# A change to a kernel

A Trainium2 kernel in raw Bass. Each change is traced through the code before it is run; then its result is given, and at the end why.

## The inputs

From the reference program:

~~~python
D_MODEL = 1024
BATCH = 1
SEQ = 1024
DEPTH = 1
EPS = 1e-6
POOL_WINDOWS = (2, 4, 8, 16)
POOL_GROUP = D_MODEL // 8
POOL_WIDTH = len(POOL_WINDOWS) * POOL_GROUP
DIL_PAIRS = ((128, 1), (512, 4), (2048, 16))
DIL_HEADS_PER_GROUP = 4
DIL_HEADS = len(DIL_PAIRS) * DIL_HEADS_PER_GROUP
DIL_HEAD_DIM = 64
DIL_QKV_WIDTH = DIL_HEADS * DIL_HEAD_DIM
DIL_OUT_WIDTH = DIL_HEADS_PER_GROUP * DIL_HEAD_DIM
REL_BUCKETS = 32
REL_MAX_DIST = 2048
SB_HEADS = 4
SB_HEAD_DIM = 128
SB_WIDTH = SB_HEADS * SB_HEAD_DIM
SB_BLOCK = 128
S5_WIDTH = D_MODEL // 2
S5_CH = 16
S5_GROUPS = S5_WIDTH // S5_CH
S5_STATE = 64
FFN_HIDDEN = ((8 * D_MODEL + 3 * 256 - 1) // (3 * 256)) * 256
N_BRANCHES = 4
IN_WIDTH = POOL_WIDTH + 3 * DIL_QKV_WIDTH + 3 * SB_WIDTH + S5_WIDTH
BRANCH_WIDTHS = (POOL_WIDTH, DIL_OUT_WIDTH, SB_WIDTH, S5_WIDTH)
BRANCH_WIDTH = sum(BRANCH_WIDTHS)
DN_HEAD_DIM = 128
DN_WIDTH = D_MODEL // 2
DN_HEADS = DN_WIDTH // DN_HEAD_DIM
SHORT_CONV = 4
GLA_VAL_DIM = 128
def setup_inputs(seed=0):
    out = dict(first_inputs(seed))
    for name, value in second_inputs(seed + 1).items():
        if name != "x":
            out[name + "_2"] = value
    return out
def setup_inputs(seed=0):
    import zlib
    import numpy as np
    out = dict(_drawn_inputs(seed))
    spreads = {}
    factors = {'pool_scale': 3.018,
     's5_a_re': 200.0,
     's5_a_im': 62.72,
     's5_log_dt': 64.0,
     's5_b_re': 64.0,
     's5_b_im': 64.0,
     's5_c_re': 64.0,
     's5_c_im': 64.0,
     'ffn_norm_g': 2.955}
    for name, (base, spread) in spreads.items():
        noise = np.random.default_rng([zlib.crc32(name.encode()), seed]).standard_normal(out[name].shape)
        drawn = base * np.exp(spread * noise) if base else spread * noise
        out[name] = jnp.asarray(drawn.astype(out[name].dtype))
    for name, factor in factors.items():
        out[name] = (out[name] * factor).astype(out[name].dtype)
    return out
~~~

## The kernel

This version passes the check below. Parts that the changes do not touch are left out, as marked.

~~~python
import math
import numpy as np
import concourse.bass as bass
from concourse import mybir
from concourse.alu_op_type import AluOpType as ALU
F32 = mybir.dt.float32
F32R = mybir.dt.float32r
I32 = mybir.dt.int32
ACT = mybir.ActivationFunctionType
AXX = mybir.AxisListType.X
T = 1024
NEG = -1.0e30
# ... lines 13 to 33 left out
def shape_constants():
# ... lines 35 to 49 left out
    cnt = np.zeros((128, 4, 16), np.float32)
# ... lines 51 to 76 left out
class Lane:
    def __init__(self, sem):
        self.sem, self.n = sem, 0
    def next(self):
        self.n += 16
        return self.sem, self.n
class Noted:
    def activation(self, *a, **k):
        return lambda e: e.activation(*a, **k)
    def affine_select(self, *a, **k):
        return lambda e: e.affine_select(*a, **k)
    def copy(self, *a, **k):
        return lambda e: e.copy(*a, **k)
    def dma_start(self, *a, **k):
        return lambda e: e.dma_start(*a, **k)
    def matmul(self, *a, **k):
        return lambda e: e.matmul(*a, **k)
    def memset(self, *a, **k):
        return lambda e: e.memset(*a, **k)
    def mul(self, *a, **k):
        return lambda e: e.mul(*a, **k)
# ... lines 98 to 103 left out
    def tensor_copy(self, *a, **k):
        return lambda e: e.tensor_copy(*a, **k)
    def tensor_reduce(self, *a, **k):
        return lambda e: e.tensor_reduce(*a, **k)
    def tensor_scalar(self, *a, **k):
        return lambda e: e.tensor_scalar(*a, **k)
    def tensor_tensor(self, *a, **k):
        return lambda e: e.tensor_tensor(*a, **k)
# ... lines 112 to 116 left out
class Queue:
    def __init__(self, name, sem):
        self.name, self.sem, self.ops, self.extra, self.last = name, sem, [], [], None
    def op(self, fn, *waits):
        t = Tok(self)
        flat = points(self.extra) + points(waits)
        self.extra = []
        call = fn(NOTED) if fn is not None else None
        self.ops.append((t, flat, call, None))
        self.last = t
        return t
# ... lines 128 to 130 left out
        tt, w, f, _ = self.ops.pop()
        self.ops.append((tt, w, f, sem))
        return t
    def mark(self):
        for _, waits, _, _ in self.ops:
            for w in waits:
                w.sig = True
    def number(self):
        n = 0
        for t, _, _, dsem in self.ops:
            if dsem is None and t.sig:
                n += 1
                t.sem, t.val = self.sem, n
    def emit(self, eng):
        seen = {}
        for t, waits, fn, dsem in self.ops:
# ... lines 147 to 158 left out
            if dsem is not None:
# ... lines 160 to 164 left out
        self.ap, self.free = ap, []
class Rot:
    def __init__(self, aps):
        self.bufs, self.n = [a if isinstance(a, Buf) else Buf(a) for a in aps], 0
    def take(self):
        b = self.bufs[self.n % len(self.bufs)]
        self.n += 1
        return b
def weight_plan():
    plan = []
    def tiles(name, fts, kt, k0=0):
        for ft in fts:
            plan.append((name, ft, k0, kt))
    def merge(b, kt):
        for ft in range(8):
            plan.append(("w_gate", b * 8 + ft, 0, 8))
            plan.append((f"w_br{b}", ft, 0, kt))
    tiles("w_in", range(34, 38), 8)
    tiles("w_glu", [x for i in range(4) for x in (i, i + 4)], 4)
    merge(3, 4)
    tiles("w_in", range(0, 4), 8)
    merge(0, 4)
    for g in range(3):
# ... lines 188 to 194 stand in the diff
    for n in FFN_CUT:
        tiles("w_up", [x for i in range(k0, k0 + n) for x in (i, i + 22)], 8)
        tiles("w_down", range(8), n, k0)
        k0 += n
    tiles("w_in2", [28], 8)
# ... lines 200 to 206 left out
    k0 = 0
# ... lines 208 to 212 left out
def build(nc, A, out, scr, spill, bsc, dump=None):
    from contextlib import ExitStack
    ctx = ExitStack()
    with ctx:
# ... lines 217 to 221 left out
        top = [(nc.sbuf_base + 63) // 64 * 64]
        high = [0]
        names = [0]
        def sb(shape, dt=F32):
            n = 4
            for s in shape[1:]:
                n *= s
            names[0] += 1
            h = nc.alloc_sbuf_tensor_at(f"t{names[0]}", list(shape), dt, offset=top[0])
            top[0] += (n + 63) // 64 * 64
            high[0] = max(high[0], top[0])
            return h[tuple(slice(None) for _ in shape)]
# ... lines 234 to 239 left out
        def dma(q, o, i, *waits, lane=None):
            sem, val = lane.next() if lane else (new_sem(), 16)
# ... lines 242 to 250 stand in the diff
            return toks
        def probe(name, ap, *waits):
            if dump is not None and name in dump:
                t = dma(sp, dump[name], ap, *waits)
                dumps.append(t)
                open_dma.append(t)
        V = sb([128, NV])
        v_tok = dma(sp, V, A["vecs"])
        def vec(name, i=0, n=1):
            a = VCOLS[name][0]
            return V[:, a + i:a + i + n]
# ... lines 262 to 278 left out
        RAW, SPL, AHEAD = 3, 3, 2
# ... lines 280 to 285 left out
        w_dma, w_ready, w_at = {}, {}, [0, 0, 0]
        def w_load(i):
            name, ft, k0, kt = plan[i]
            s = i % RAW
            src = A[name][ft, :, k0:k0 + kt, :]
            w_dma[i] = sp.dma(raw_sem[s], 16 * (i // RAW + 1), lambda e: e.dma_start(raws[s][:, 0:kt, :], src), raw_free[s])
        def w_split(i):
            name, ft, k0, kt = plan[i]
            s, r = i % SPL, i % RAW
            if i == 0:
                for n in range(RAW):
                    w_load(n)
            a = act.op(lambda e: e.copy(whis[s][:, 0:kt, :], raws[r][:, 0:kt, :]), w_dma[i], spl_free[s])
            d = dve.op(lambda e: e.tensor_tensor(wlos[s][:, 0:kt, :], raws[r][:, 0:kt, :],
                                                 whis[s][:, 0:kt, :].bitcast(F32), ALU.subtract), a, w_dma[i], spl_free[s])
            raw_free[r] = [a, d]
            if i + RAW < len(plan):
                w_load(i + RAW)
            w_ready[i] = [a, d]
        def w_next(name, ft, k0=0):
            i = w_at[2]
            assert plan[i][:3] == (name, ft, k0), (plan[i], name, ft, k0)
            w_at[2] += 1
            while w_at[1] <= min(i + AHEAD, len(plan) - 1):
                w_split(w_at[1])
                w_at[1] += 1
# ... lines 312 to 318 stand in the diff
            b = mmps.take()
            ps = b.ap
            t = None
            for k in range(kt):
                hi, lo, rdy = xs[k]
                steps = [(whis, hi), (whis, lo), (wlos, hi)]
                for n, (w, x) in enumerate(steps):
                    for h in range(2):
                        def f(e, w=w, x=x, h=h, k=k, n=n):
# ... lines 328 to 336 stand in the diff
            return [a, d]
        def ones_sum(tiles, ps, free):
            t, n = None, len(tiles)
            out_t = []
            for k, (x, r) in enumerate(tiles):
# ... lines 342 to 346 left out
        def inv_root(src, n, dst, *waits):
            act.op(lambda e: e.preload_act_table_set("natural_log_exp_and_others"))
            a = act.op(lambda e: e.activation(dst, src, ACT.Ln, scale=1.0 / n, bias=epsc), e_tok, *waits)
# ... lines 350 to 355 left out
                    state["last"] = dve.op(lambda e: e.tensor_tensor(acc, acc, tmps[i], ALU.add), a, state["last"])
# ... lines 357 to 373 left out
                        state["last"] = dve.op(lambda e: e.tensor_scalar(acc, x, col, None, ALU.mult), rdy, free, v_tok)
                    else:
                        state["last"] = dve.op(lambda e: e.scalar_tensor_tensor(acc, x, col, acc, ALU.mult, ALU.add), rdy, state["last"])
# ... lines 377 to 380 left out
                    state["last"] = dve.op(lambda e: e.tensor_tensor(acc, x0, x, ALU.add), r0, rdy, free)
                else:
                    state["last"] = dve.op(lambda e: e.tensor_tensor(acc, acc, x, ALU.add), rdy, state["last"])
                return state["last"]
            return add
        def split_scaled(dst, src, col, *waits):
            a = act.op(lambda e: e.activation(dst[0], src, ACT.Identity, scale=col), *waits)
            d = dve.op(lambda e: e.scalar_tensor_tensor(dst[1], src, col, dst[0].bitcast(F32), ALU.mult, ALU.subtract), a, *waits)
            return [a, d]
        def mean_square_inv(tiles, n, tmp, dst, ps_buf, dst_free=None):
# ... lines 391 to 393 left out
            for k, (x, r) in enumerate(tiles):
                b = tmp.take()
                a = act.op(lambda e, b=b, x=x: e.activation(b.ap, x, ACT.Square), r, b.free)
                for h in range(2):
                    t = pe.op(lambda e, b=b, h=h, k=k: e.matmul(ps[:, h * 512:(h + 1) * 512], ones, b.ap[:, h * 512:(h + 1) * 512],
                                                                start=(k == 0), stop=(k == len(tiles) - 1)), a, ps_buf.free if k == 0 else None, o_tok)
                b.free = [t]
            a, x = inv_root(ps, n, dst, t, dst_free)
            ps_buf.free = [a]
            return x
# ... lines 404 to 409 stand in the diff
                d = dve.op(lambda e, b=b, k=k: e.scalar_tensor_tensor(b.ap, X[:, k, :], vec(gname, k), rstd, ALU.mult, ALU.mult),
                           r, b.free, v_tok)
                rr = split((dst[0][:, k, :], dst[1][:, k, :]), b.ap, d)
                b.free = rr
                res.append(rr)
            return res
        def centred(X, sums, mu, tmp, rstd, col=None, first=None):
# ... lines 417 to 453 left out
        XH = (sb([128, 8, T], F32R), sb([128, 8, T], F32R))
        base_x = top[0]
        def bias_rows():
# ... lines 457 to 469 left out
            bs_t = dma(sp, bsc, brow, wr)
            return bs_t
        def s5_prepare():
            keep0 = top[0]
            top[0] = base_x + 16 * 4 * T
            u_at = top[0]
            U = sb([128, 4, T])
            sgl_at = top[0]
            BC = sb([128, 4, 16, 16])
            bct = dma(sp, BC.rearrange("p a b c -> p a (b c)"), A["s5bc"])
            cpos = sb([128, 128])
# ... lines 481 to 486 stand in the diff
                return last[0]
            def ts(o, i, s1, s2, op0, op1=None):
                if s2 is None:
                    return d(lambda e: e.tensor_scalar(o, i, s1, None, op0))
                return d(lambda e: e.tensor_scalar(o, i, s1, s2, op0, op1))
            def tt(o, a, b, op):
                return d(lambda e: e.tensor_tensor(o, a, b, op))
            def stt(o, a, s, b, op0, op1):
# ... lines 495 to 511 left out
            dt_, mag, th, t1, t2, t3, co, si, cr, ci, tau, t4, nr, ni = W
# ... lines 513 to 520 left out
            c3 = 2 * math.pi - c1 - c2
            stt(th, t1, -c1, th, ALU.mult, ALU.add)
# ... lines 523 to 528 stand in the diff
            for cf in (1.0 / 120, -1.0 / 6, 1.0):
                tt(t3, t3, t2, ALU.mult)
# ... lines 531 to 551 left out
            tt(cr, cr, t1, ALU.mult)
            tt(ci, ni, ar, ALU.mult)
# ... lines 554 to 566 stand in the diff
            tt(PI[:, 1, :], mag, si, ALU.mult)
            for m in (1, 2, 4):
                a, o = slice(1, m + 1), slice(m + 1, 2 * m + 1)
                bro = lambda x: x[:, m:m + 1, :].to_broadcast([128, m, 16])
                tt(PR[:, o, :], PR[:, a, :], bro(PR), ALU.mult)
# ... lines 572 to 582 left out
            last[0] = [last[0], bct]
            tt(Br, BC[:, 0, :, :], b3(cr), ALU.mult)
            tt(q2, BC[:, 1, :, :], b3(ci), ALU.mult)
            tt(Br, Br, q2, ALU.subtract)
# ... lines 587 to 603 stand in the diff
        m_addr = top[0]
        merged = sb([128, 8, T])
        m_tok = [None] * 8
        y_addr = top[0]
        Y = (sb([128, 4, T], F32R), sb([128, 4, T], F32R))
        base_y = top[0]
        first_merge = [True]
        def conditioning(j0):
            adr = [sb([128, T]) for _ in range(3)]
            ada = [sb([128, T]) for _ in range(2)]
            lds, use = {}, {}
            def load(i):
                j, k = j0 + i // 8, i % 8
                lds[i] = dma(sp, adr[i % 3], A["w_ada"][k, :, j * T:(j + 1) * T], use.get(i - 3), lane=alane[i % 3])
            load(0)
            load(1)
            d = None
            for i in range(16):
                yield
                if i + 2 < 16:
                    load(i + 2)
                j, k, a, x = j0 + i // 8, i % 8, ada[i // 8], adr[i % 3]
                if k == 0:
                    d = dve.op(lambda e: e.tensor_scalar(a, x, cond[:, 0:1], None, ALU.mult), lds[i], cs_t)
                else:
                    d = dve.op(lambda e: e.scalar_tensor_tensor(a, x, cond[:, k:k + 1], a, ALU.mult, ALU.add), lds[i], d)
                use[i] = [d]
                if k == 7:
                    if i == 7:
                        yield
                    pb = pbufs[3]
                    for f in range(8):
                        t = pe.op(lambda e: e.matmul(pb.ap[:, f:f + 1], a[:, f * 128:(f + 1) * 128], ones[:, 0:1], start=True, stop=True),
                                  d, pb.free, o_tok)
                    v = dve.op(lambda e: e.tensor_tensor(mod[:, 8 * j:8 * j + 8], pb.ap[:, 0:8], vec("b_ada", 8 * j, 8), ALU.add), t, v_tok)
                    if j in (1, 2, 4, 5):
# ... lines 640 to 656 stand in the diff
                        g.free = [d]
                        m_tok[ft] = [d]
                        return [d]
                    d = dve.op(lambda e: e.tensor_tensor(g.ap, ps, g.ap, ALU.mult), t, gt)
                    d2 = dve.op(lambda e: e.tensor_tensor(merged[:, ft, :], merged[:, ft, :], g.ap, ALU.add), d, m_tok[ft])
                    g.free = [d2]
                    m_tok[ft] = [d2]
# ... lines 664 to 669 stand in the diff
            for _ in side:
                pass
            first_merge[0] = False
            if not done:
                barrier()
                top[0] = mark
        def s5():
            ut = []
            U, sgl_at, BC, cpos, cp_tok, PR, PI, Br, Bi, mag, tau, tt, stt, last, s5_top = s5_pre
# ... lines 679 to 698 stand in the diff
                full = [128, 8, 9, 16]
                pr = PR[:, :, ii].rearrange("p k i -> p i k").unsqueeze(3).to_broadcast(full)
                pi = PI[:, :, ii].rearrange("p k i -> p i k").unsqueeze(3).to_broadcast(full)
                c_r = BC[:, 2, ii, :].unsqueeze(2).to_broadcast(full)
# ... lines 703 to 720 left out
                for gl in range(2):
                    pb = (pA, pB)[gl]
                    g = slice(16 * hf + gl, 16 * hf + 16, 2)
                    pb.free = [act.op(lambda e: e.copy(Ks[:, g, :], pb.ap[0:16, :].rearrange("p (a b) -> p a b", a=8)), t)]
# ... lines 725 to 733 stand in the diff
            top[0] = keep
            work += [sb([128, 1024]) for _ in range(2)]
            H = [sb([128, 8, 128]) for _ in range(2)]
# ... lines 737 to 744 stand in the diff
                v4 = lambda x: x.rearrange("p (a b c) -> p a b c", a=8, b=8)
                pr = PR[:, 7::-1, ii].rearrange("p k i -> p i k").unsqueeze(3).to_broadcast(full)
                pi = PI[:, 7::-1, ii].rearrange("p k i -> p i k").unsqueeze(3).to_broadcast(full)
                b_r = Br[:, ii, :].unsqueeze(2).to_broadcast(full)
# ... lines 749 to 756 left out
                ug = []
# ... lines 758 to 779 left out
                for n, pb in enumerate((pA, pB)):
                    for q in range(8):
                        for gl in range(2):
# ... lines 783 to 788 stand in the diff
                                                     cpos.unsqueeze(1).to_broadcast([128, 8, 128]), ALU.mult), wt_t, ug, cp_tok, last[0])
                k1 = dve.op(lambda e: e.tensor_scalar(Q, P, MAGIC, MAGIC, ALU.add, ALU.subtract), q)
                k2 = dve.op(lambda e: e.tensor_tensor(Q, P, Q, ALU.subtract), k1)
                s_t = act.op(lambda e: e.activation(S, Q, ACT.Sin, scale=2 * math.pi), k2)
# ... lines 793 to 815 left out
                for fl in range(2):
# ... lines 817 to 819 left out
                    for j in range(4):
                        for gl in range(2):
                            rows = slice(64 * gl, 64 * gl + 64)
                            n = 4 * fl + j
# ... lines 824 to 830 stand in the diff
                    cp = [act.op(lambda e: e.copy(dst.rearrange("p (t j g c) -> p g t j c", t=8, j=4, g=2)[:, gl, :, :, :],
                                                  pb.ap.rearrange("p (g j t c) -> p g t j c", g=2, j=4, t=8)[:, gl, :, :, :]), t, b6)
# ... lines 833 to 837 left out
                    uv = U[:, f, :].rearrange("p (c t) -> p t c", t=8)
                    y1 = dve.op(lambda e: e.scalar_tensor_tensor(uv, uv, vec("s5_d", f), v8(pt.ap), ALU.mult, ALU.add), t)
# ... lines 840 to 845 stand in the diff
            for f in range(4):
                y2 = act.op(lambda e, f=f: e.activation(U[:, f, :], U[:, f, :], ACT.Gelu_apprx_tanh), yt[f])
# ... lines 848 to 852 left out
            res = []
            outs = []
            for f in range(4):
                g = sgl.take()
                hold = {}
# ... lines 858 to 861 left out
                def sig(ps, t):
                    a = act.op(lambda e: e.activation(g.ap, ps, ACT.Sigmoid), t, g.free)
                    dd = dve.op(lambda e, f=f: e.tensor_tensor(U[:, f, :], U[:, f, :], g.ap, ALU.mult), a, hold["d"])
                    g.free = [dd]
# ... lines 866 to 923 stand in the diff
            QK = sb([128, 4, T])
            Vf = sb([128, 2, T])
            Vt = sb([128, 8, 256])
            sbuf_s = Rot([sb([128, 4, 256]) for _ in range(3)])
# ... lines 928 to 934 left out
            for g in range(3):
# ... lines 936 to 938 left out
                for n, h in enumerate(HN_):
                    src = bass.AP(tensor=bsc.tensor, offset=bsc.offset + (h * 3 + g) * 384, ap=[[1, 128], [1, 256]])
# ... lines 941 to 948 left out
                vt_t = []
# ... lines 950 to 960 left out
                def block_scores(u):
                    blk = u["blk"]
                    full = (g == 0 and blk > 0) or (g == 1 and blk % 2 == 1)
                    W = 256 if full else 128
                    pb = sc_ps.take()
                    s4 = pb.ap.rearrange("p (h c) -> p h c", h=4)
                    k0 = (blk - 1) * 128 if full else blk * 128
# ... lines 968 to 971 left out
                    S = sbuf_s.take()
# ... lines 973 to 980 left out
                    st = stat.take()
                    O = ot.take()
# ... lines 983 to 990 left out
                def block_values(u):
                    blk, W, k0, S, O, ex, d2 = (u[n] for n in ("blk", "W", "k0", "S", "O", "ex", "d2"))
# ... lines 993 to 1004 left out
                def block_out(u):
                    blk, W, k0, O, ex, d2, p, pc = (u[n] for n in ("blk", "W", "k0", "O", "ex", "d2", "p", "pc"))
# ... lines 1007 to 1026 left out
                units = [dict(blk=b) for b in range(8)]
# ... lines 1028 to 1036 left out
        def dil_combine(stores):
            R = sb([128, 3, 8, 264])
            rt = [dma(sp, R[:, g, :, :], scr[g].rearrange("(a p) c -> p a c", p=128), stores) for g in range(3)]
            M = sb([128, 8, 4])
            E = sb([128, 3, 8, 4])
            D = sb([128, 8, 4])
            D2 = sb([128, 8, 4])
            m = [R[:, g, :, 256:260] for g in range(3)]
            dn = [R[:, g, :, 260:264] for g in range(3)]
            a = dve.op(lambda e: e.tensor_tensor(M, m[0], m[1], ALU.max), rt)
            a = dve.op(lambda e: e.tensor_tensor(M, M, m[2], ALU.max), a)
            x = []
            for g in range(3):
                s = dve.op(lambda e, g=g: e.tensor_tensor(E[:, g, :, :], m[g], M, ALU.subtract), a)
                x.append(act.op(lambda e, g=g: e.activation(E[:, g, :, :], E[:, g, :, :], ACT.Exp), s))
            d = dve.op(lambda e: e.tensor_tensor(D, E[:, 0, :, :], dn[0], ALU.mult), x)
            for g in (1, 2):
                d1 = dve.op(lambda e, g=g: e.tensor_tensor(D2, E[:, g, :, :], dn[g], ALU.mult), d)
                d = dve.op(lambda e: e.tensor_tensor(D, D, D2, ALU.add), d1)
            d = dve.op(lambda e: e.reciprocal(D, D), d)
            o = []
            for g in range(3):
                f = dve.op(lambda e, g=g: e.tensor_tensor(E[:, g, :, :], E[:, g, :, :], D, ALU.mult), d)
                for h in range(4):
                    v = R[:, g, :, 64 * h:64 * h + 64]
                    o.append(dve.op(lambda e, g=g, v=v, h=h: e.tensor_tensor(
                        v, v, E[:, g, :, HN_[h]:HN_[h] + 1].to_broadcast([128, 8, 64]), ALU.mult), f))
            y = R[:, 0, :, 0:256]
            s1 = dve.op(lambda e: e.tensor_tensor(y, y, R[:, 1, :, 0:256], ALU.add), o)
            s2 = dve.op(lambda e: e.tensor_tensor(y, y, R[:, 2, :, 0:256], ALU.add), s1)
            probe("dil", R[:, 0, :, 0:256], s2)
            res = []
            yc = sb([128, T])
            yc_free = []
            for f in range(2):
                pb = mmps.take()
                for a_ in range(8):
                    t = pe.op(lambda e, a_=a_, f=f, pb=pb: e.transpose(pb.ap[:, a_ * 128:(a_ + 1) * 128],
                                                                       R[:, 0, a_, 128 * f:128 * f + 128], ident), s2, pb.free)
                c = dve.op(lambda e, pb=pb: e.tensor_copy(yc, pb.ap), t, yc_free)
                pb.free = [c]
                r = split((Y[0][:, f, :], Y[1][:, f, :]), yc, c)
                yc_free = r
                res.append(r)
            return res
# ... lines 1082 to 1098 stand in the diff
            zp = Rot(banks[2:6])
            op = Rot(banks[6:8])
            prp = Rot([pairs[0]])
            res = []
# ... lines 1103 to 1115 stand in the diff
                x = act.op(lambda e: e.activation(t1[:, cs], t1[:, cs], ACT.Exp, scale=-1.0), x)
                x = act.op(lambda e: e.activation(t1[:, cs], t1[:, cs], ACT.Ln, bias=1.0), x)
# ... lines 1118 to 1123 left out
            def weights(u):
# ... lines 1125 to 1129 left out
                m2 = pe.op(lambda e: e.matmul(z.ap[:, cs], negO, acc[:, cs], start=False, stop=True, skip_group_check=True), acc_t[0], no_t)
# ... lines 1131 to 1137 left out
            def values(u):
# ... lines 1139 to 1146 left out
                if kb == 0:
                    h, qs = u["h"], slice(u["qc"] * 512, u["qc"] * 512 + 512)
                    r = split((Y[0][:, h, qs], Y[1][:, h, qs]), ob.ap, t)
# ... lines 1150 to 1162 stand in the diff
                r = []
                for qc in range(2):
                    nk = 4 * qc + 4
                    o = {"r": r}
                    for kb in range(nk - 1, -1, -1):
                        off = max(0, kb - 4 * qc) * 128
                        units.append(dict(h=h, qc=qc, kb=kb, cs=slice(off, 512), qs=slice(qc * 512 + off, qc * 512 + 512),
# ... lines 1170 to 1187 stand in the diff
        probe("sb0", Y[0].bitcast(F32), yt)
        barrier()
        for b_ in mmps.bufs:
            b_.free = []
        top[0] = mark
        keep = top[0]
        top[0] += 2 * 4 * T
        WX = (sb([128, 4, T], F32R), sb([128, 4, T], F32R))
        top[0] = keep
        mx = []
        def early(ft, ready):
# ... lines 1199 to 1205 stand in the diff
            r = split((Y[0][:, k, :], Y[1][:, k, :]), merged[:, 4 + k, :], m_tok[4 + k], merge_end)
            mx.append((Y[0][:, k, :], Y[1][:, k, :], r))
        X2 = merged
        keep, xls = top[0], []
# ... lines 1210 to 1212 left out
        top[0] = keep
# ... lines 1214 to 1216 left out
        top[0] = base_y
# ... lines 1218 to 1221 left out
        for ft in range(8):
# ... lines 1223 to 1233 left out
        top[0] = y_addr
        def ffn(Xacc, rdy, wu, wd, hx, conv, out_scale, rstd, root, tail):
            H = (sb([128, 6, T], F32R), sb([128, 6, T], F32R))
            PADW = 2
# ... lines 1238 to 1245 left out
            k0 = 0
            for n in FFN_CUT:
                hs = []
                for i in range(n):
                    u = uv.take()
                    got = {}
# ... lines 1252 to 1303 left out
        mark = top[0]
# ... lines 1305 to 1316 left out
        def tail1(sgb, uvb):
            sa, st_ = sgb[0].ap[:, 0:T], sgb[1].ap[:, 0:T]
            add, last = square_sum(sa, [st_], sgb[0].free, sgb[1].free)
# ... lines 1320 to 1333 left out
        if dump is not None and "x3" in dump:
            barrier()
        top[0] = mark
        sh_a, sc_a, gt_a, sh_f, sc_f, gt_f = (lambda k, o=o, n=1: mod[:, o + k:o + k + n] for o in (0, 8, 16, 24, 32, 40))
        cmb = []
        for n, (g, o, sc, sh) in enumerate((("ln0_g", "ln0_b", sc_a, sh_a), ("ln1_g", "ln1_b", sc_f, sh_f))):
# ... lines 1340 to 1346 left out
        def modulated(X, ready, c, tmp):
            gs, bs, _, _, tok = cmb[c]
            res = []
# ... lines 1350 to 1360 left out
        rstd = sb([128, T])
        keep = top[0]
        tmp = Rot([sb([128, T]) for _ in range(3)])
        rfin, mu = sb([128, T]), sb([128, T])
        t1 = tails[1]
        pb = mmps.take()
        t = ones_sum([(t1["sq"], t1["last"]())], pb.ap, pb.free)[-1]
        a, fin = inv_root(pb.ap, T, rfin, t)
        pb.free = [a]
# ... lines 1370 to 1374 left out
        barrier()
        top[0] = keep
        X1 = X2
        O = X1
        def at_address(addr, shape):
            keep = top[0]
# ... lines 1381 to 1468 left out
        def by_token(src, ready, dst, put, scale=None):
# ... lines 1470 to 1513 left out
        barrier()
# ... lines 1515 to 1520 left out
            WB.append({k: at_address(x + j * tile_b // 2, [128, 512]) for j, k in enumerate(("M", "Tm", "Y", "Ml"))})
        rot = Rot(banks[0:8])
        units = [[(2 * (b % 4) + x, 2 * (b // 4) + hh) for x in range(2) for hh in range(2)] for b in range(8)]
        sl = [slice(128 * n, 128 * n + 128) for n in range(4)]
        v3 = lambda z: z.rearrange("p (n c) -> p n c", n=4)
        def prep(b, wb):
# ... lines 1527 to 1529 left out
            fr = wb.get("free", [])
# ... lines 1531 to 1536 left out
            m3 = mS.unsqueeze(1).to_broadcast([128, 4, 128])
            m4 = mT.unsqueeze(1).to_broadcast([128, 4, 128])
            d1 = dve.op(lambda e: e.scalar_tensor_tensor(v3(Tm), v3(bg.ap), -1.0, m3, ALU.mult, ALU.add), tg, fr, ms_t)
            d2 = dve.op(lambda e: e.tensor_tensor(v3(Yy), v3(bg.ap), m4, ALU.add), tg, fr, mt_t)
# ... lines 1541 to 1607 left out
        barrier()
# ... lines 1609 to 1624 left out
        S = [[small[2 * h], small[2 * h + 1]] for h in range(4)]
# ... lines 1626 to 1670 left out
        barrier()
# ... lines 1672 to 1688 left out
        def gated_norm(o, rdy, gname, z, z_t, f, held=None):
# ... lines 1690 to 1800 left out
        top[0] = base_g
# ... lines 1802 to 1807 left out
        bt = barrier()
        rt = [dma(sp, X1[:, k, :], spill[:, k, :], bt, sp_t, lane=lane8[k]) for k in range(8)]
        xa = []
        tmp = Rot([sb([128, T]) for _ in range(3)])
        mu, sum1 = sb([128, T]), sb([128, T])
        add1 = plain_sum(sum1)
        for ft in range(8):
# ... lines 1815 to 1822 left out
        top[0] = mark
        acc = ffn(X1, al, "w_up2", "w_down2", HX2, True, gt_f, None, None, tail2)
        probe("preln2", X1, acc)
        if dump is not None and "preln2" in dump:
            barrier()
        top[0] = mark
        tmp = Rot([sb([128, T]) for _ in range(2)])
        rstd, mu = sb([128, T]), sb([128, T])
# ... lines 1831 to 1833 left out
        st = [dma(sp, out[:, k, :], X1[:, k, :], xo[k], lane=lane8[k]) for k in range(8)]
# ... lines 1835 to 1841 left out
        print("sbuf", high[0], "sems", sem_n[0], [len(q.ops) for q in queues]) if dump is not None else None
# ... lines 1843 to 1878 left out
    st = lambda v: v.reshape(16, 128, 16)
# ... lines 1880 to 1895 left out
def kernel(**inputs):
# ... lines 1897 to 1900 left out
    A = {k: nc.dram_tensor("in_" + k, v.shape, F32, kind="ExternalInput").ap() for k, v in arrays.items()}
# ... lines 1902 to 1904 left out
    bsc = nc.dram_tensor("bsc", (4, 3, 384), F32, kind="Internal").ap()
# ... lines 1906 to 1909 left out
~~~

## The check

Each version is built for the chip and then run in the instruction-level simulator with its race detector on. The run must end, and the outputs must be finite and agree with the reference within bounds. A version can fail by a data race, a semaphore race, a deadlock, NaN or inf, wrong values, a read of memory that it has not written, or a refusal by the build. The simulator fills memory that was never written with NaN and refuses most reads of bytes that still belong to an earlier tile.

## Change 1, to the kernel above

~~~diff
--- before.py
+++ after.py
@@ -188,7 +188,7 @@
         tiles("w_in", [4 + 2 * g, 5 + 2 * g, 10 + 2 * g, 11 + 2 * g, 16 + 2 * g, 17 + 2 * g], 8)
     merge(1, 2)
     for h in range(4):
-        tiles("w_in", [30 + h, 22 + h, 26 + h], 8)
+        tiles("w_in", [22 + h, 26 + h, 30 + h], 8)
     merge(2, 4)
     tiles("w_out", range(8), 8)
     k0 = 0
@@ -242,9 +242,9 @@
             return q.dma(sem, val, lambda e: e.dma_start(o, i), phase[0], *waits)
         def lanes(n):
             return [Lane(new_sem()) for _ in range(n)]
-        def barrier():
+        def barrier(hold=(pe, act, dve, pool)):
             toks = [q.last for q in (pe, act, dve, pool) if q.last is not None] + open_dma
-            for q in (pe, act, dve, pool):
+            for q in hold:
                 q.extra = q.extra + toks
             phase[0] = list(toks)
             del open_dma[:]
@@ -312,7 +312,7 @@
             return i
         pbufs = [Buf(p) for p in pairs]
         mmps = Rot(pbufs[0:3])
-        def product(name, ft, xs, evac, k0=0):
+        def product_steps(name, ft, xs, evac, k0=0):
             i = w_next(name, ft, k0)
             s, kt = i % SPL, plan[i][3]
             assert kt == len(xs)
@@ -328,9 +328,15 @@
                             return e.matmul(ps[:, h * 512:(h + 1) * 512], w[s][:, k, :], x[:, h * 512:(h + 1) * 512],
                                             start=(k == 0 and n == 0), stop=(k == kt - 1 and n == 2))
                         t = pe.op(f, (b.free + w_ready[i]) if k == 0 and n == 0 else None, rdy if n == 0 else None)
+                if k < kt - 1:
+                    yield None
             spl_free[s] = [t]
             b.free = evac(ps, t)
-            return b.free
+            yield b.free
+        def product(*args, **kw):
+            for r in product_steps(*args, **kw):
+                pass
+            return r
         def split(dst, src, *waits):
             a = act.op(lambda e: e.copy(dst[0], src), *waits)
             d = dve.op(lambda e: e.tensor_tensor(dst[1], src, dst[0].bitcast(F32), ALU.subtract), a, *waits)
@@ -404,6 +410,9 @@
         def rms_split(X, rdy, gname, dst, tmp, rstd):
             pb = mmps.take()
             r = mean_square_inv([(X[:, k, :], rdy[k]) for k in range(8)], T, tmp, rstd, pb)
+            while w_at[1] <= AHEAD:
+                w_split(w_at[1])
+                w_at[1] += 1
             res = []
             for k in range(8):
                 b = tmp.take()
@@ -481,6 +490,13 @@
             cp_tok = dma(sp, cpos, A["c_tpos"][:, 0:128])
             W = [sb([128, 16]) for _ in range(14)]
             WI = sb([128, 16], I32)
+            PR, PI = sb([128, 9, 16]), sb([128, 9, 16])
+            Br, Bi = sb([128, 16, 16]), sb([128, 16, 16])
+            s5_top = top[0]
+            top[0] = u_at
+            q1 = sb([128, 4, 16])
+            q2 = sb([128, 16, 16])
+            top[0] = keep0
             last = [v_tok]
             def d(fn):
                 last[0] = dve.op(fn, last[0])
@@ -523,6 +539,7 @@
             stt(th, t1, -c2, th, ALU.mult, ALU.add)
             stt(th, t1, -c3, th, ALU.mult, ALU.add)
             ts(tau, th, 1.0 / (2 * math.pi), None, ALU.mult)
+            yield None
             ts(t1, th, 0.25, None, ALU.mult)
             tt(t2, t1, t1, ALU.mult)
             ts(t3, t2, 1.0 / 362880, -1.0 / 5040, ALU.mult, ALU.add)
@@ -554,13 +571,6 @@
             tt(t2, nr, ai, ALU.mult)
             tt(ci, ci, t2, ALU.subtract)
             tt(ci, ci, t1, ALU.mult)
-            PR, PI = sb([128, 9, 16]), sb([128, 9, 16])
-            Br, Bi = sb([128, 16, 16]), sb([128, 16, 16])
-            keep = top[0]
-            top[0] = u_at
-            q1 = sb([128, 4, 16])
-            q2 = sb([128, 16, 16])
-            top[0] = keep
             d(lambda e: e.memset(PR[:, 0, :], 1.0))
             d(lambda e: e.memset(PI[:, 0, :], 0.0))
             tt(PR[:, 1, :], mag, co, ALU.mult)
@@ -587,17 +597,18 @@
             tt(Bi, BC[:, 1, :, :], b3(cr), ALU.mult)
             tt(q2, BC[:, 0, :, :], b3(ci), ALU.mult)
             tt(Bi, Bi, q2, ALU.add)
-            r = U, sgl_at, BC, cpos, cp_tok, PR, PI, Br, Bi, mag, tau, tt, stt, last, top[0]
-            top[0] = keep0
-            return r
-        s5_pre = s5_prepare()
+            r = U, sgl_at, BC, cpos, cp_tok, PR, PI, Br, Bi, mag, tau, tt, stt, last, s5_top
+            yield r
+        s5_steps = s5_prepare()
+        next(s5_steps)
         X = sb([128, 8, T])
         tmp = Rot([sb([128, T]) for _ in range(2)])
         rstd = sb([128, T])
         lane8 = lanes(8)
         x_tok = [[dma(sp, X[:, k, :], A["xT"][:, k, :], lane=lane8[k])] for k in range(8)]
+        xn = rms_split(X, x_tok, "attn_g", XH, tmp, rstd)
+        s5_pre = next(s5_steps)
         bs_t = bias_rows()
-        xn = rms_split(X, x_tok, "attn_g", XH, tmp, rstd)
         XN = [(XH[0][:, k, :], XH[1][:, k, :], xn[k]) for k in range(8)]
         top[0] = base_x
         cs_t = act.op(lambda e: e.activation(cond, vec("c", 0, 8), ACT.Silu), v_tok)
@@ -640,17 +651,25 @@
                         v = dve.op(lambda e: e.tensor_scalar(mod[:, 8 * j:8 * j + 8], mod[:, 8 * j:8 * j + 8], 1.0, None, ALU.add), v)
                     pb.free = [v]
                     md2.append(v)
-        def merge(b, kt, ytok, beside=None, done=None):
-            barrier()
+        def merge(b, kt, branch, beside=None, done=None, sg_at=None):
             mark = top[0]
+            if sg_at is not None:
+                top[0] = sg_at
             sg = Rot([sb([128, T]) for _ in range(2)])
-            side = beside() if beside else iter(())
-            ys = [(Y[0][:, k, :], Y[1][:, k, :], ytok[k]) for k in range(kt)]
+            if sg_at is not None:
+                top[0] = mark
+            side = iter(())
+            ys = None
             for ft in range(8):
                 g = sg.take()
                 def gate(ps, t):
                     return [act.op(lambda e: e.activation(g.ap, ps, ACT.Sigmoid), t, g.free)]
                 gt = product("w_gate", b * 8 + ft, XN, gate)
+                if ft == 0:
+                    ytok = branch()
+                    ys = [(Y[0][:, k, :], Y[1][:, k, :], ytok[k]) for k in range(kt)]
+                    if beside:
+                        side = beside()
                 def br(ps, t):
                     if first_merge[0]:
                         d = dve.op(lambda e: e.tensor_tensor(merged[:, ft, :], ps, g.ap, ALU.mult), t, gt)
@@ -664,6 +683,7 @@
                     return [d]
                 next(side, None)
                 product(f"w_br{b}", ft, ys, br)
+                next(side, None)
                 next(side, None)
                 if done:
                     done(ft, m_tok[ft])
@@ -679,20 +699,24 @@
             top[0] = s5_top
             def u_tile(i):
                 ut.append(product("w_in", 34 + i, XN, lambda ps, t: [act.op(lambda e: e.copy(U[:, i, :], ps), t)]))
-            for i in range(4):
-                u_tile(i)
+            nonlocal mmps
+            keep_ps, mmps = mmps, Rot([pbufs[0], pbufs[1]])
+            u_tile(0)
+            u_tile(1)
             keep = top[0]
             top[0] = m_addr
             CLr, CLi = sb([128, 16, 9, 16]), sb([128, 16, 9, 16])
             M = sb([128, 32, 128])
             big_at = top[0]
             tmp = sb([128, 8, 9, 16])
+            ks_at = top[0]
             Ks = sb([16, 32, 128])
             assert top[0] <= base_y
-            mz = pool.op(lambda e: e.memset(M, 0.0), xn)
+            mz = pool.op(lambda e: e.memset(M, 0.0), xn, bs_t)
             trp = Rot([pbufs[0], pbufs[1]])
             pA, pB = pbufs[2], pbufs[3]
             flat4 = lambda x: x.rearrange("p a b c -> p (a b c)")
+            last[0] = [last[0], bs_t, xn]
             kt = []
             for hf in range(2):
                 ii = slice(8 * hf, 8 * hf + 8)
@@ -725,9 +749,11 @@
                     kt += pb.free
             mt = [dma(sp, M[16 * q:16 * q + 16, :, 16 * q:128], Ks[:, :, 0:128 - 16 * q], kt, mz) for q in range(8)]
             open_dma.extend(mt)
-            barrier()
+            u_tile(2)
             top[0] = big_at
-            Ug, WT = sb([128, 16, 128]), [sb([128, 8, 128]) for _ in range(2)]
+            Ug = sb([128, 16, 128])
+            top[0] = ks_at
+            WT = [sb([128, 8, 128]) for _ in range(2)]
             work_at = top[0]
             work = [sb([128, 1024]) for _ in range(3)]
             assert top[0] <= base_y
@@ -737,8 +763,10 @@
             yt = []
             hz = [dve.op(lambda e: e.memset(H[n][:, :, 0:1], 0.0)) for n in range(2)]
             v8 = lambda x: x.rearrange("p (a b) -> p a b", a=8)
+            last[0] = [last[0], mt]
             for hf in range(2):
-                barrier()
+                if hf:
+                    barrier((act, dve, pool))
                 ii = slice(8 * hf, 8 * hf + 8)
                 full = [128, 8, 8, 16]
                 wr, wi, wt, a0, a1 = work
@@ -783,6 +811,8 @@
                             t = pe.op(lambda e: e.matmul(pb.ap[64 * gl:64 * gl + 64, 128 * q:128 * q + 128], WT[n][:, q, 64 * gl:64 * gl + 64],
                                                          Ug[:, 2 * q + gl, :], start=True, stop=True), wt_t[n], ug, pb.free)
                     bu.append(t)
+                if hf == 0:
+                    u_tile(3)
                 S, Cc, P, Q, R = work
                 busy = [bu[-1], wt_t, ug]
                 q = dve.op(lambda e: e.tensor_tensor(v8(P), tau[:, ii].unsqueeze(2).to_broadcast([128, 8, 128]),
@@ -824,7 +854,7 @@
                             i = 8 * hf + n
                             o = pb.ap[:, 512 * gl + 128 * j:512 * gl + 128 * j + 128]
                             pe.op(lambda e: e.matmul(o, Ug[:, 2 * n + gl, :], M[:, 2 * i + gl, :], start=True, stop=False, skip_group_check=True),
-                                  ug, pb.free)
+                                  ug, mt, pb.free)
                             for m, (w, x) in enumerate(((H[0], CLr), (H[1], CLi))):
                                 t = pe.op(lambda e: e.matmul(o, w[rows, n, :], x[rows, i, 1:9, :].rearrange("p a b -> p (a b)"),
                                                              start=False, stop=(m == 1), skip_group_check=True), b5, b6, hz)
@@ -840,6 +870,7 @@
                     pt.free = [y1]
                     yt.append(y1)
             barrier()
+            mmps = keep_ps
             top[0] = sgl_at
             sgl = Rot([sb([128, T]) for _ in range(2)])
             yr = []
@@ -866,58 +897,62 @@
                     outs.append(dd)
                     return [a]
                 lastmm = product("w_glu", f + 4, gx, sig)
-            barrier()
             probe("s5", U, outs)
             for f in range(4):
-                res.append(split((Y[0][:, f, :], Y[1][:, f, :]), U[:, f, :], outs[f]))
+                res.append(split((Y[0][:, f, :], Y[1][:, f, :]), U[:, f, :], outs[f], lastmm, pe.last))
             return res
         mark = top[0]
         open_dma.append(bs_t)
         yt = s5()
-        barrier()
+        barrier((act, dve, pool))
         top[0] = mark
-        merge(3, 4, yt, lambda: conditioning(0))
+        merge(3, 4, lambda: yt, lambda: conditioning(0))
         def pool_branch():
             PADW = 16
             cnt, cn_t = const("cnt")
             pw = sb([128, 4, 128])
             pw_t = dma(sp, pw, A["pool_w"])
             res = []
-            bufs = [sb([128, PADW + T]) for _ in range(3)]
-            z = [dve.op(lambda e, b=b: e.memset(b[:, 0:PADW], 0.0)) for b in bufs]
-            tail = []
-            for g in range(4):
+            sets = [[sb([128, PADW + T]) for _ in range(3)] for _ in range(2)]
+            z = [[dve.op(lambda e: e.memset(b[:, 0:PADW], 0.0)) for b in bufs] for bufs in sets]
+            free = [[], []]
+            def window(g):
                 w = (2, 4, 8, 16)[g]
-                u, s, s2 = bufs
-                ut = product("w_in", g, XN, lambda ps, t: [act.op(lambda e: e.copy(u[:, PADW:], ps), t, tail)])
+                u, s, s2 = sets[g % 2]
+                zz, fr = z[g % 2], free[g % 2]
+                ut = product("w_in", g, XN, lambda ps, t: [act.op(lambda e: e.copy(u[:, PADW:], ps), t, fr)])
                 src, dst, lt, step = u, s, ut, 1
                 while step < w:
-                    sh = step
-                    lt = [dve.op(lambda e, src=src, dst=dst, sh=sh: e.tensor_tensor(
-                        dst[:, PADW:], src[:, PADW:], src[:, PADW - sh:PADW + T - sh], ALU.add), lt, z, tail)]
+                    lt = [dve.op(lambda e: e.tensor_tensor(dst[:, PADW:], src[:, PADW:], src[:, PADW - step:PADW + T - step], ALU.add), lt, zz, fr)]
                     src, dst = dst, (s2 if dst is s else s)
                     step *= 2
-                m1 = dve.op(lambda e, src=src: e.tensor_tensor(dst[:, PADW:PADW + 16], src[:, PADW:PADW + 16],
-                                                               cnt[:, 16 * g:16 * g + 16], ALU.mult), lt, cn_t)
-                m2 = dve.op(lambda e, src=src: e.tensor_scalar(dst[:, PADW + 16:], src[:, PADW + 16:], 1.0 / w, None, ALU.mult), lt)
+                m1 = dve.op(lambda e: e.tensor_tensor(dst[:, PADW:PADW + 16], src[:, PADW:PADW + 16], cnt[:, 16 * g:16 * g + 16], ALU.mult), lt, cn_t)
+                m2 = dve.op(lambda e: e.tensor_scalar(dst[:, PADW + 16:], src[:, PADW + 16:], 1.0 / w, None, ALU.mult), lt)
                 m3 = dve.op(lambda e: e.tensor_tensor(dst[:, PADW:], dst[:, PADW:], u[:, PADW:], ALU.subtract), m1, m2)
+                return src, dst, m3
+            def mixed(g, src, dst, m3):
                 b = mmps.take()
                 for h in range(2):
-                    t = pe.op(lambda e, h=h, b=b, dst=dst: e.matmul(b.ap[:, h * 512:(h + 1) * 512], pw[:, g, :],
-                                                                    dst[:, PADW + h * 512:PADW + (h + 1) * 512], start=True, stop=True),
-                              m3, b.free, pw_t)
-                y = act.op(lambda e, b=b, src=src: e.activation(src[:, PADW:], b.ap, ACT.Identity, scale=vec("pool_s", g)), t, m3)
+                    t = pe.op(lambda e: e.matmul(b.ap[:, h * 512:(h + 1) * 512], pw[:, g, :], dst[:, PADW + h * 512:PADW + (h + 1) * 512],
+                                                 start=True, stop=True), m3, b.free, pw_t)
+                y = act.op(lambda e: e.activation(src[:, PADW:], b.ap, ACT.Identity, scale=vec("pool_s", g)), t, m3)
                 b.free = [y]
                 r = split((Y[0][:, g, :], Y[1][:, g, :]), src[:, PADW:], y)
-                tail = r
+                free[g % 2] = r
                 res.append(r)
+            held = None
+            for g in range(4):
+                now = (g,) + window(g)
+                if held:
+                    mixed(*held)
+                held = now
+            mixed(*held)
             return res
-        barrier()
+        barrier((act, dve, pool))
         yt = pool_branch()
-        probe("pool0", Y[0].bitcast(F32), yt)
-        barrier()
+        barrier((act, dve, pool))
         top[0] = mark
-        merge(0, 4, yt, lambda: conditioning(2))
+        merge(0, 4, lambda: yt, lambda: conditioning(2))
         def dil_branch():
             blkm, bk_t = const("blk")
             bias = sb([128, 4, 256])
@@ -1082,17 +1117,28 @@
         barrier()
         top[0] = y_addr
         st = dil_branch()
-        barrier()
+        barrier((act, dve, pool))
         top[0] = mark
-        yt = dil_combine(st)
-        barrier()
+        def combined():
+            r = dil_combine(st)
+            barrier((act, dve, pool))
+            top[0] = mark + 2 * 4 * T
+            return r
+        top[0] = mark + 2 * 4 * T
+        merge(1, 2, combined, lambda: conditioning(4), sg_at=mark)
         top[0] = mark
-        merge(1, 2, yt, lambda: conditioning(4))
         def sb_branch():
             negU, nu_t = const("negU")
             negO = sb([128, 128])
             no_t = dve.op(lambda e: e.memset(negO, -1.0))
-            qT, kT, vf = sb([128, T]), sb([128, T]), sb([128, T])
+            vf = sb([128, T])
+            keep = top[0]
+            top[0] = y_addr + 3 * 4 * T
+            qk = [[sb([128, T])], None]
+            top[0] = y_addr + 7 * 4 * T
+            qk[0].append(sb([128, T]))
+            top[0] = keep
+            qk[1] = [sb([128, T]) for _ in range(2)]
             Vt = sb([128, 8, 128])
             wk = Rot([(sb([128, 512]), sb([128, 512])) for _ in range(5)])
             acc = sb([128, 512])
@@ -1103,13 +1149,14 @@
             prev = []
             acc_t = [None]
             nonlocal mmps
-            keep = mmps
+            keep_ps = mmps
             mmps = prp
             def scores(u):
                 kb, cs, qs, ds = u["kb"], u["cs"], u["qs"], u["ds"]
                 z = u["z"] = zp.take()
                 w = u["w"] = wk.take()
                 t1, t2 = w.ap
+                qT, kT = qk[u["h"] % 2]
                 zt = pe.op(lambda e: e.matmul(z.ap[:, cs], kT[:, kb * 128:kb * 128 + 128], qT[:, qs], start=True, stop=True),
                            u["rdy"], z.free)
                 x = act.op(lambda e: e.activation(t1[:, cs], z.ap[:, cs], ACT.Abs), zt, w.free)
@@ -1150,13 +1197,21 @@
                     ob.free = r
                     u["o"]["r"].extend(r)
             act.op(lambda e: e.preload_act_table_set("natural_log_exp_and_others"))
-            def v_tile(h, free):
-                return product("w_in", 30 + h, XN, lambda ps, t: [act.op(lambda e: e.copy(vf, ps), t, free)])
-            nv_t = v_tile(0, None)
+            def qkv(h, free, vfree):
+                qT, kT = qk[h % 2]
+                for q_t in product_steps("w_in", 22 + h, XN, lambda ps, t: [act.op(lambda e: e.mul(qT, ps, 128.0 ** -0.5), t, free)]):
+                    yield None
+                for k_t in product_steps("w_in", 26 + h, XN, lambda ps, t: [dve.op(lambda e: e.tensor_copy(kT, ps), t, free)]):
+                    yield None
+                for v_t in product_steps("w_in", 30 + h, XN, lambda ps, t: [act.op(lambda e: e.copy(vf, ps), t, vfree)]):
+                    yield None
+                yield q_t, k_t, v_t
+            read = [[], []]
+            for q_t, k_t, v_t in (x for x in qkv(0, [], []) if x):
+                pass
             for h in range(4):
-                v_t = nv_t
-                q_t = product("w_in", 22 + h, XN, lambda ps, t: [act.op(lambda e: e.mul(qT, ps, 128.0 ** -0.5), t, prev)])
-                k_t = product("w_in", 26 + h, XN, lambda ps, t: [dve.op(lambda e: e.tensor_copy(kT, ps), t, prev)])
+                if h:
+                    q_t, k_t, v_t = got
                 vt_t = transposes(vf, lambda ps, t: [dve.op(lambda e: e.tensor_copy(Vt.rearrange("p a b -> p (a b)"), ps), t, prev)],
                                   8, v_t, prp.take())
                 units = []
@@ -1170,18 +1225,24 @@
                                           ds=slice(off, off + 128) if kb >= 4 * qc else None, first=(kb == nk - 1), o=o,
                                           rdy=[q_t, k_t, vt_t]))
                 n = len(units)
+                got = None
+                side = qkv(h + 1, read[(h + 1) % 2], vt_t) if h < 3 else iter(())
                 for i in range(n + 3):
-                    if i == n and h < 3:
-                        nv_t = v_tile(h + 1, vt_t)
+                    if i > 0:
+                        got = next(side, got) or got
+                        got = next(side, got) or got
                     if i < n:
                         scores(units[i])
                     if 0 <= i - 2 < n:
                         weights(units[i - 2])
                     if 0 <= i - 3 < n:
                         values(units[i - 3])
+                for x in side:
+                    got = x or got
                 prev = [units[-1]["t"], units[-1]["a"]]
+                read[h % 2] = [units[-1]["t"]]
                 res.append(r)
-            mmps = keep
+            mmps = keep_ps
             return res
         barrier()
         yt = sb_branch()
@@ -1199,7 +1260,7 @@
             if ft < 4:
                 r = split((WX[0][:, ft, :], WX[1][:, ft, :]), merged[:, ft, :], ready)
                 mx.append((WX[0][:, ft, :], WX[1][:, ft, :], r))
-        merge(2, 4, yt, done=early)
+        merge(2, 4, lambda: yt, done=early)
         merge_end = [pe.last]
         probe("merged", merged, m_tok)
         for k in range(4):
~~~

### Trace

1. Hunks in order.
 - `weight_plan`: per head the order becomes q, k, v.
 - `barrier(hold=...)`: of pe, act, dve and pool, only the named queues receive the tokens.
 - `product` becomes a generator with a wrapper.
 - `rms_split` splits weights 0 to 2 early.
 - `s5_prepare` yields once midway. PR, PI, Br, Bi, q1 and q2 are allocated earlier, and `bias_rows` now comes after `rms_split`.
 - `merge` issues its first gate before calling `branch()`, and has `sg_at`.
 - `s5`: u tiles are spread out, PSUM is narrowed to pairs 0 and 1, one barrier goes, and Ug and WT get new addresses.
 - The tail of `s5`, `pool_branch`, the dilated merge and `sb_branch` are rescheduled.

2. Weight order. `sb_branch` issues `22 + h`, `26 + h`, `30 + h`, equal to the new plan. Merge issues gate, then branch; `dil_combine` and the deferred lambdas consume no weight. The assertion in `w_next` holds on the printed consumers. The early split leaves `w_at[1]` = 3, and the first `w_next` needs `w_at[1] > 2`, so no index is split twice.

3. Generator `product_steps`. For kt = 8 it yields None seven times, then `b.free`. The wrapper keeps the last value. In `qkv` the loop variables hold the last yield, and the final yield is the tuple. Three tiles give 8 + 8 + 8 + 1 = 25 yields. With n = 4 + 8 = 12 units, i runs 0 to 14, so 28 calls are made from i = 1; `next(side, got) or got` keeps the tuple. This is consistent.

4. `sb_branch` buffers. Head 0 uses `y_addr + 3*4*T` and `+ 7*4*T`, which are Y[0] tile 3 and Y[1] tile 3. Would head 3's result overwrite head 0's or head 2's q and k? Head 3 writes `Y[0][:, 3, :]`, while head 2 used that same storage. The split follows head 3's own accumulation on PE, and PE runs matmuls in order, so head 2's reads are finished. Head 3 itself reads `qk[1]`. Closed by `qT, kT = qk[u["h"] % 2]`.

5. `s5` PSUM. pA and pB are `pbufs[2]`, `pbufs[3]`; the u tiles now take pairs 0 and 1 through the same Buf objects as `trp`, so `.free` is shared. `keep_ps` is restored after a full `barrier()`. No bank is shared without its free list on the printed lines.

6. U against q1 and q2. `top[0] = u_at` puts q1 at U's first 256 bytes and q2 in the next 1024, inside `U[:, 0, :]`. The second half of `s5_prepare` now follows `rms_split` on DVE and uses q2 up to `tt(Bi, Bi, q2, ALU.add)`. `u_tile(0)` writes with `act.op(lambda e: e.copy(U[:, i, :], ps), t)`, waiting only on PE. That PE chain waits on `xn` and weight 0, both issued before the second half. Does anything later tie ACT or PE to DVE? Only the left-out body of `bias_rows` could. This is a possible race, open on the printed lines; before the change, `xn` came after all of these DVE operations.

7. New s5 addresses, in bytes from `m_addr`. CLr and CLi are 16*9*16*4 = 9216 each, ending at 18432. M is 32*128*4 = 16384, so `big_at` = 34816. `tmp = sb([128, 8, 9, 16])` is 4608, so `ks_at` = 39424. Ks takes 16384 and ends at 55808.

8. Second layout. `Ug = sb([128, 16, 128])` at `big_at` is 8192 bytes, 34816 to 43008. Then `top[0] = ks_at` and the two WT tiles of 4096 lie at 39424 to 43520 and 43520 to 47616. WT[0] and Ug share 39424 to 43008, that is 3584 bytes, or `Ug[:, 9:16, :]` against the first seven q blocks of WT[0]. The old line allocated WT after Ug, so they were disjoint. `assert top[0] <= base_y` sees only 47616 + 3*4096 = 59904 against 65536 and does not catch it.

9. Are both live together? The matmul reads `WT[n][:, q, 64 * gl:64 * gl + 64]` and `Ug[:, 2 * q + gl, :]` and waits on `wt_t[n], ug`. At q = 0 it reads WT[0] block 0, stored at Ug's groups 9 and 10 boundary region (39424 = group 9 exactly). At q = 4, gl = 1 it reads Ug group 9, the same bytes. One of the writers has destroyed the other's data on every schedule, so the version cannot be correct.

10. How it shows first. Ug's upper 3584 bytes also lie over Ks, which the DMAs `mt` still read: `dma(sp, M[...], Ks[...], kt, mz)`. The barrier after them is gone. The replacement is `last[0] = [last[0], mt]`, which orders only DVE work chained on `last`, and so the WT inputs. For hf = 0 the inner barrier is skipped by `if hf:`. A fill of Ug by ACT or by a DMA therefore has no printed wait on `mt`. A DMA's data is known to have landed or been read by its completion semaphore, as the Trainium skill's DMA page says about dependent accesses, and elapsed issue time does not order them.

11. The lines that fill Ug and WT are left out. If one in-order queue filled both after the `mt` wait, the clash would remain. With Ug filled by one queue and WT by another, the two writes to 39424 to 43008 are unordered, since each needs only its own sources. That arrangement, or the `mt` overlap, is a detected race before any output comparison.

12. Remaining places. M's readers now wait on `mt`, which closes the removed barrier for M; `mz` waits on `xn, bs_t`. In the tail of `s5`, Y is rewritten under `lastmm, pe.last`, which closes the in-place reuse. `merge(1, ...)` keeps sg at `mark` and R from `mark + 8192`, disjoint. PE is not held after `dil_branch`; its PSUM allocation is left out, so reuse of its banks by the first gate stays undecided. `pool_branch` alternates two sets with `free[g % 2] = r`: g = 2 waits for g = 0's split, issued before `window(2)`. That is closed.

13. Weighing. The overlap of Ug and WT is certain by arithmetic and corrupts the s5 branch on any schedule. Since Ug also covers bytes of Ks with the barrier removed, and U covers q2, an unordered access is likely to be reported while running, before values are compared. The forecast is a data race.

Verdict before the run: it fails with a data race (chance of passing: 4 in 100).

### Result

The version failed with a data race.

~~~text
RaceCondition: Single-core race (core 0)
WRITE(t59_107) without proper synchronization with prior op READ(t58_106) that updates s28 to 16, but this WRITE only waited on s28 >= 0. The prior op is SDMA packets on HWDGE queue of SP (qSPDynamicHW) engines 0,1,2,3,4,5,6,7,8,9,10,11,12,13,14,15 (#23 on engine 0).
Prior Instruction I-24216 :  SP DMACopy wait:S[s4]>=1 out=[dt.float32@t56_104_set:[[4096, 16], [1, 4096]]] in=[dt.float32@t58_106_set:[[4096, 16], [1, 4096]]] queue=qSPDynamicHW mode=Copy oob_is_err=True cce_op=AluOpType.bypass single_packet=False ant_dge_precooked=False  update:S[s28]+=16
Current Instruction I-16679 : ACT TensorCopy wait:S[s1]>=20 out=[dt.float32@t59_107_set+1024:[[2048, 128], [1, 1024]]] in=[dt.float32@PS_set+1024:[[4096, 128], [1, 1024]]]  update:S[s2]++1
~~~

## Trying a fix

Steps 8 and 10 found it: t59_107 is Ug (2048 elements), t58_106 is Ks and t56_104 is M. The ACT copy at +1024 covers 38912 to 43008, reaching Ks at 39424 while the s28 DMA reads. Advancing `ks_at` past Ug cures both overlaps.

~~~diff
--- before.py
+++ after.py
@@ -710,5 +710,5 @@
             big_at = top[0]
             tmp = sb([128, 8, 9, 16])
-            ks_at = top[0]
+            ks_at = top[0] = big_at + 4 * 16 * 128
             Ks = sb([16, 32, 128])
             assert top[0] <= base_y
~~~

Ug ends at 43008, where Ks and later WT begin, so the reported bytes and the WT clash separate. Ks ends at 59392 and the work tiles at 63488, below 65536. Ug still reuses tmp, likely ordered through DVE and PE. The remaining risks are q2 under U, which this run passed without a report, and PE left free after the dilated branch. A second fault could still show there. Chance of passing: 84 in 100.

The patched version passed the check.

The run confirms that Ug no longer meets a DMA read of Ks, nor WT; it was not run on a chip. The patch cures the fault: it adds no wait, keeps the barrier out, and gives up only 3584 bytes left unused before Ks. That reuse of tmp by Ug is ordered through DVE and PE stays a guess at left-out lines, which the run did not contradict. The overlap of q2 and U was not mended.

## Why change 1 failed

The rule that decides the case is in the Trainium skill's page on DMA: the full completion count shows that a DMA is finished with its bytes, and issue order does not, so an engine's later write to its source is safe once it is ordered after that count, or if it uses other bytes. Before the change, the `barrier()` after `open_dma.extend(mt)` gave ACT those waits. On a chip the unpatched fill could overwrite Ks before it was copied, giving wrong values in M; that was not run.

The trace in hindsight. Steps 7, 8 and 10 decided it. Step 10 named the pair: Ks read by `mt`, and a fill of Ug by ACT with no printed wait.

Step 1 is false in "Ug and WT get new addresses". Ug stays at 34816 and WT moves from 43008 to 39424. So the overlap of Ug and Ks is old, and the removed barrier had protected it. Its "one barrier goes" is an undercount for `s5`: the `barrier()` before `probe("s5", U, outs)` is gone too, and `if hf:` skips the inner one at hf = 0, which would also have held ACT for `mt`.

Step 9 is false in "groups 9 and 10 boundary region": 39424 is the boundary of groups 8 and 9.

Step 13 puts the overlap of Ug and WT first. It is a real second fault, cured by the same line in the patched version, but the message names the read of Ks. Step 11 rested on left-out fill lines; the message shows that ACT fills the upper half of Ug.

The doubts in step 6 (q2 under U) and step 12 (PE not held) stand in lines that the patched version keeps. The check did not object.

To carry over. When a barrier is replaced by waits on one chain, list every buffer that reuses bytes a DMA still reads, and check that each queue writing there is ordered after that DMA's completion. When an allocation cursor is reset, recompute the address ranges, since an assert on the end address does not see an overlap inside.
